# A change to a kernel

A Trainium2 kernel in Tile. Each change is traced through the code before it is run; then its result is given, and at the end why.

## The inputs

From the reference program:

~~~python
D_MODEL = 1024
BATCH = 1
SEQ = 512
DEPTH = 1
D_CONV = D_MODEL // 2
CONV_WIDTH = 31
GROUP_DIM = 64
N_HEADS = 8
N_KV_HEADS = 2
HEAD_DIM = 64
D_ATTN = N_HEADS * HEAD_DIM
D_KV = N_KV_HEADS * HEAD_DIM
WINDOW = 128
BLOCK = 128
D_IN = 2 * D_CONV + D_ATTN + 2 * D_KV
N_GROUPS = 4
EXPERTS_PER_GROUP = 8
N_EXPERTS = N_GROUPS * EXPERTS_PER_GROUP
TOP_K = 2
D_EXPERT = D_MODEL // 4
ALPHA = (2.0 * DEPTH) ** 0.25
BETA = (8.0 * DEPTH) ** -0.25
EPS = 1e-5
NEG_INF = -1e30
kernel_name = "hymba_conformer_swa_sink_hmoe_deepnorm_adaln"
_drawn_inputs = setup_inputs
def setup_inputs(seed: int = 0) -> dict:
    key = jax.random.key(seed)
    ks = jax.random.split(key, 32)
    L, D = DEPTH, D_MODEL
    nrm = lambda k, shp, s: jax.random.normal(k, shp, jnp.float32) * s
    col_scale = jnp.concatenate([
        jnp.full((2 * D_CONV,), BETA), jnp.ones((D_ATTN + D_KV,)), jnp.full((D_KV,), BETA)])
    return {
        "x": nrm(ks[0], (BATCH, SEQ, D), 1.0),
        "c": nrm(ks[1], (BATCH, D), 1.0),
        "w_ada": nrm(ks[2], (L, D, 6 * D), 0.5 * D ** -0.5),
        "b_ada": nrm(ks[3], (L, 6 * D), 0.02),
        "w_in": nrm(ks[4], (L, D, D_IN), D ** -0.5) * col_scale,
        "b_in": nrm(ks[5], (L, D_IN), 0.02),
        "conv_w": nrm(ks[6], (L, CONV_WIDTH, D_CONV), CONV_WIDTH ** -0.5),
        "conv_b": nrm(ks[7], (L, D_CONV), 0.02),
        "conv_ln_g": 1.0 + nrm(ks[8], (L, D_CONV), 0.02),
        "conv_ln_b": nrm(ks[9], (L, D_CONV), 0.02),
        "conv_out_g": 1.0 + nrm(ks[10], (L, D_CONV), 0.02),
        "sinks": nrm(ks[11], (L, N_HEADS), 0.5),
        "attn_out_g": 1.0 + nrm(ks[12], (L, D_ATTN), 0.02),
        "w_out": nrm(ks[13], (L, D_CONV + D_ATTN, D), (D_CONV + D_ATTN) ** -0.5 * BETA),
        "b_out": nrm(ks[14], (L, D), 0.02),
        "ln1_g": 1.0 + nrm(ks[15], (L, D), 0.02),
        "ln1_b": nrm(ks[16], (L, D), 0.02),
        "w_router_group": nrm(ks[17], (L, D, N_GROUPS), D ** -0.5),
        "b_router_group": nrm(ks[18], (L, N_GROUPS), 0.01),
        "w_router_expert": nrm(ks[19], (L, D, N_EXPERTS), D ** -0.5),
        "b_router_expert": nrm(ks[20], (L, N_EXPERTS), 0.01),
        "w_gate": nrm(ks[21], (L, N_EXPERTS, D, D_EXPERT), D ** -0.5 * BETA),
        "w_up": nrm(ks[22], (L, N_EXPERTS, D, D_EXPERT), D ** -0.5 * BETA),
        "w_down": nrm(ks[23], (L, N_EXPERTS, D_EXPERT, D), D_EXPERT ** -0.5 * BETA),
        "ln2_g": 1.0 + nrm(ks[24], (L, D), 0.02),
        "ln2_b": nrm(ks[25], (L, D), 0.02),
    }
def setup_inputs(seed=0):
    import zlib
    import numpy as np
    out = dict(_drawn_inputs(seed))
    spreads = {}
    factors = {'b_ada': 4.806,
     'b_in': 5.545,
     'conv_b': 7.882,
     'conv_ln_g': 8.0,
     'conv_ln_b': 8.0,
     'conv_out_g': 8.0,
     'sinks': 8.0,
     'attn_out_g': 8.0,
     'b_out': 8.0,
     'ln1_g': 2.848,
     'ln1_b': 2.85,
     'w_router_group': 4.556,
     'b_router_group': 8.0,
     'w_router_expert': 4.519,
     'b_router_expert': 8.0,
     'w_gate': 4.15,
     'w_up': 3.991,
     'w_down': 4.012,
     'ln2_g': 2.859,
     'ln2_b': 2.806}
    for name, (base, spread) in spreads.items():
        noise = np.random.default_rng([zlib.crc32(name.encode()), seed]).standard_normal(out[name].shape)
        drawn = base * np.exp(spread * noise) if base else spread * noise
        out[name] = __import__('jax').numpy.asarray(drawn.astype(out[name].dtype))
    for name, factor in factors.items():
        out[name] = (out[name] * factor).astype(out[name].dtype)
    return out
~~~

## The kernel

This version passes the check below. Parts that the changes do not touch are left out, as marked.

~~~python
from contextlib import ExitStack
import concourse.bass as bass
import concourse.tile as tile
from concourse import mybir
from concourse.masks import make_identity
from concourse._compat import with_exitstack
F32 = mybir.dt.float32
F32R = mybir.dt.float32r
BF = mybir.dt.bfloat16
I32 = mybir.dt.int32
U32 = mybir.dt.uint32
AF = mybir.ActivationFunctionType
ALU = mybir.AluOpType
ET = mybir.EngineType
AX = mybir.AxisListType
P = 128
SEQ = 512
D = 1024
NB = 4
KD = 8
NE = 32
FE = 256
DC = 512
TAPS = 31
ALPHA = 2.0 ** 0.25
EPS = 1e-5
BIGN = -1e30
NOSLOT = 4096.0
@with_exitstack
def hymba_block(ctx, tc, x, c, w_ada, b_ada, w_in, b_in, conv_w, conv_b, conv_ln_g, conv_ln_b,
# ... lines 31 to 37 left out
    def pool(name, bufs=1, **kw):
        return ctx.enter_context(tc.tile_pool(name=name, bufs=bufs, **kw))
# ... lines 40 to 44 left out
    ps = ps1.enter_context(tc.tile_pool(name="ps", bufs=1, space=bass.MemoryType.PSUM))
    mid = ExitStack()
    pm_ = mid.enter_context(tc.tile_pool(name="mid", bufs=1))
    p1 = ExitStack()
    ph = p1.enter_context(tc.tile_pool(name="ph", bufs=1, side="right"))
    pc1 = p1.enter_context(tc.tile_pool(name="cst1", bufs=1, side="right"))
    inp = ExitStack()
    pi = inp.enter_context(tc.tile_pool(name="inp", bufs=1, side="right"))
    def psA(name):
        return ps.tile([P, 512], F32, tag="A", name=name, bufs=4)
    def psB(name):
        return ps.tile([P, 512], F32, tag="B", name=name, bufs=2)
    def pstp(name):
        return ps.tile([P, 512], F32, tag="tp", name=name, bufs=2)
    def w4(name, dt=F32):
        return pr.tile([P, D], dt, tag="w4", name=name, bufs=4)
    def k2(name, dt=F32):
        return ph.tile([P, 512], dt, tag="k2", name=name, bufs=3)
    def bcast(ap, n):
        return bass.AP(tensor=ap.tensor, offset=ap.offset, ap=[[0, n]] + [list(a) for a in ap.ap])
    V, S, G = nc.vector, nc.scalar, nc.gpsimd
    class InOrder:
        def matmul(self, *a, **kw):
            return tc.keep_in_program_order(nc.tensor.matmul(*a, **kw))
        def transpose(self, *a, **kw):
            return tc.keep_in_program_order(nc.tensor.transpose(*a, **kw))
    T = InOrder()
    class Ring:
        def __init__(self, pl, n):
            self.pl, self.n, self.todo, self.out, self.end = pl, n, [], 0, 0
        def push(self, key, load):
            self.todo.append((key, load))
            self.pump()
        def pump(self):
            while self.todo and self.out < self.end + self.n:
                key, load = self.todo.pop(0)
                ck[key] = self.pl.tile([P, 2048], F32, tag="ck", name="ck_" + "_".join(map(str, key)))
                load(ck[key])
                self.out += 1
        def done(self, n=1):
            self.end += n
            self.pump()
    ck = {}
    RW, RS = Ring(ringW, NRW), Ring(ringS, NRS)
# ... lines 89 to 91 left out
    xacc = cst.tile([P, NB, D], F32, name="xacc")
# ... lines 93 to 97 left out
    def later_load(dst, src):
        small_loads.append((dst, src))
    def some(n):
        for _ in range(min(n, len(small_loads))):
            nc.sync.dma_start(*small_loads.pop(0))
    def stage_rows(key, src, n):
        r = nrow[0]
        rows[key] = r
        nrow[0] += n
        later_load(stg[r:r + n, :], src)
# ... lines 108 to 120 left out
    bm = pc1.tile([P, 2, 512], F32, tag="bm", name="bm")
# ... lines 122 to 124 left out
    sinkb = pc1.tile([P, 8], F32, name="sinkb")
    later_load(sinkb, bcast(sinks[0], P))
    brb = pc1.tile([P, 40], F32, name="brb")
# ... lines 128 to 130 left out
    wr = pc1.tile([P, KD, 40], F32, name="wr")
# ... lines 132 to 134 left out
    l1g = cst.tile([P, KD], F32, name="l1g")
    later_load(l1g, ln1_g[0].rearrange("(p k) -> p k", k=KD))
    l1b = cst.tile([P, KD], F32, name="l1b")
    later_load(l1b, ln1_b[0].rearrange("(p k) -> p k", k=KD))
    def load_ada0(i, h):
        def go(t):
            src = w_ada[4 * h * P:4 * (h + 1) * P, 0:2048].rearrange("(kk p) (v q n) -> p kk v q n", kk=4, v=2, q=4)
            tv = t.rearrange("p (kk v n) -> p kk v n", kk=4, v=2)
            for kk in range(4):
                nc.sync.dma_start(tv[:, kk], src[:, kk, :, i, :])
                if i and kk % 2:
                    some(1)
        return go
    def load_in(c0, c1=None):
        def go(t):
            tv = t.rearrange("p (k c) -> p k c", k=KD)
            if c1 is None:
                nc.sync.dma_start(tv, w_in[:, c0:c0 + 256].rearrange("(k p) c -> p k c", p=P))
            else:
                for s, c_ in enumerate((c0, c1)):
                    nc.sync.dma_start(tv[:, :, s * P:(s + 1) * P], w_in[:, c_:c_ + P].rearrange("(k p) c -> p k c", p=P))
        return go
    def load_ada(s, k):
        return lambda t: nc.sync.dma_start(t, w_ada[k * P:(k + 1) * P, s * 2048:(s + 1) * 2048])
    def load_quarter(i):
        cs = slice(i * 256, (i + 1) * 256)
        RS.push(("a0", i, 0), load_ada0(i, 0))
        nc.sync.dma_start(xacc[:, :, cs], x[:, cs].rearrange("(b p) n -> p b n", p=P))
        RS.push(("a0", i, 1), load_ada0(i, 1))
        for g in range(2):
            tv = ck["u", g].rearrange("p (k c) -> p k c", k=KD)[:, 2 * i:2 * i + 2, :]
            nc.sync.dma_start(tv, w_in[cs, g * DC:g * DC + 256].rearrange("(k p) c -> p k c", p=P))
    for g in range(2):
        RW.push(("u", g), lambda t: None)
    load_quarter(0)
    load_quarter(1)
    ident = cst.tile([P, P], F32, name="ident")
    make_identity(nc, ident)
    identb = pc1.tile([P, P], BF, name="identb")
    G.tensor_copy(identb, ident)
    sel = pc1.tile([P, 1], F32, name="sel")
    V.tensor_reduce(sel, ident[:, 0:P:32], axis=AX.X, op=ALU.add)
    bd = pc1.tile([P, P], F32, name="bd")
# ... lines 178 to 180 left out
    gsc = pc1.tile([P, 1], F32, name="gsc")
    V.memset(gsc, 1.0)
    V.memset(gsc[0:64, :], 1.0 / ALPHA)
    on512 = pc1.tile([P, P], F32, name="on512")
    V.memset(on512, 1.0 / DC)
    onesb = pc1.tile([P, P], BF, name="onesb")
    V.memset(onesb, 1.0)
    triu = pc1.tile([P, P], BF, name="triu")
    G.affine_select(out=triu, in_=onesb, pattern=[[1, P]], compare_op=ALU.is_gt, fill=0.0,
                    base=0, channel_multiplier=-1)
    maskf = k2("maskf")[:, 0:256]
    V.memset(maskf, 0.0)
    G.affine_select(out=maskf[:, 0:128], in_=maskf[:, 0:128], pattern=[[1, P]],
                    compare_op=ALU.is_gt, fill=BIGN, base=0, channel_multiplier=-1)
    G.affine_select(out=maskf[:, 128:256], in_=maskf[:, 128:256], pattern=[[-1, P]],
                    compare_op=ALU.is_ge, fill=BIGN, base=0, channel_multiplier=1)
    maskb = pc1.tile([P, 256], BF, name="maskb")
    G.tensor_copy(maskb, maskf)
    iota1 = cst.tile([P, 512], F32, name="iota1")
    G.iota(iota1, pattern=[[1, 512]], base=0, channel_multiplier=0, allow_small_or_imprecise_dtypes=True)
    iota0 = cst.tile([P, 32], F32, name="iota0")
    G.iota(iota0, pattern=[[1, 32]], base=0, channel_multiplier=0, allow_small_or_imprecise_dtypes=True)
    epst = cst.tile([P, 1], F32, name="epst")
    V.memset(epst, EPS)
    mhalf = cst.tile([P, 1], F32, name="mhalf")
    V.memset(mhalf, -0.5)
    s4 = pc1.tile([P, NB, 2, 4], F32, name="s4")
# ... lines 208 to 210 left out
    tp = pstp("tp_stc")
    T.transpose(tp[:, 0:24], stc, ident[0:24, 0:24])
    colc = pc1.tile([P, 24], F32, name="colc")
    V.tensor_copy(colc, tp[:, 0:24])
    sil = pc1.tile([P, KD], F32, name="sil")
    S.activation(sil, colc[:, 0:KD], AF.Sigmoid)
    V.tensor_mul(sil, sil, colc[:, 0:KD])
    crep = pc1.tile([P, KD, 32], F32, tag="crep", name="crep")
    V.tensor_copy(crep, sil[:, :, None].to_broadcast([P, KD, 32]))
    bsc1 = pc1.tile([P, KD], F32, name="bsc1")
    V.tensor_scalar(bsc1, colc[:, 16:24], 1.0, None, op0=ALU.add)
    col = pc1.tile([P, 64], F32, name="col")
    cw = pc1.tile([P, NB, 32], F32, name="cw")
    def C(key, i=0, n=1):
        r = rows[key] + i
        return col[:, r:r + n]
    def columns():
        tp = pstp("tp_stg")
        T.transpose(tp[:, 0:64], stg, ident[0:64, 0:64])
        V.tensor_copy(col, tp[:, 0:64])
        tp = pstp("tp_cw")
        for g in range(4):
            T.transpose(tp[:, g * 32:g * 32 + TAPS], cws[:, g * P:(g + 1) * P], ident[:TAPS, :TAPS])
        V.tensor_copy(cw[:, :, 0:TAPS], tp[:, :P].rearrange("p (g t) -> p g t", t=32)[:, :, 0:TAPS])
    xT = ph.tile([P, KD, SEQ], F32, tag="b16", name="xT", bufs=1)
    def x_t(k):
        tp = pstp("tp_x")
        for b in range(NB):
            T.transpose(tp[:, b * P:(b + 1) * P], xacc[:, b, k * P:(k + 1) * P], ident)
        (V.tensor_copy if k % 2 else S.copy)(xT[:, k, :], tp)
    def ada0(acc, i, h):
        t = ck["a0", i, h].rearrange("p (kk n) -> p kk n", kk=4)
        for j in range(4):
            T.matmul(acc[j * 32:(j + 1) * 32, :], crep[:, 4 * h + j, :], t[:, j, :], start=h == 0, stop=h == 1,
                     tile_position=(0, j * 32))
        RS.done()
    sh1 = pc1.tile([P, KD], F32, name="sh1")
    sc1 = pc1.tile([P, KD], F32, name="sc1")
    def finish0(acc, i):
        ms = pi.tile([P, 512], F32, tag="ms0", name="ms0")
        V.tensor_copy(ms[:, 0:256], acc[:, 0:256])
        S.copy(ms[:, 256:512], acc[:, 256:512])
        pc = pstp("pc0")[:, 0:4]
        for q in range(4):
            T.matmul(pc[:, q:q + 1], ms[:, q * P:(q + 1) * P], sel, start=True, stop=True)
        ks = slice(2 * i, 2 * i + 2)
        V.tensor_add(sc1[:, ks], pc[:, 2:4], bsc1[:, ks])
        V.tensor_add(sh1[:, ks], pc[:, 0:2], colc[:, 8 + 2 * i:10 + 2 * i])
    hh = pi.tile([P, KD, SEQ], F32R, name="hh")
    hl = pi.tile([P, KD, SEQ], F32R, name="hl")
    def h_hi(k):
        if k % 2:
            V.tensor_scalar(hh[:, k, :], xT[:, k, :], sc1[:, k:k + 1], sh1[:, k:k + 1], op0=ALU.mult, op1=ALU.add)
        else:
            S.activation(hh[:, k, :], xT[:, k, :], AF.Identity, bias=sh1[:, k:k + 1], scale=sc1[:, k:k + 1])
    def h_lo(k):
        V.tensor_scalar(xT[:, k, :], xT[:, k, :], sc1[:, k:k + 1], sh1[:, k:k + 1], op0=ALU.mult, op1=ALU.add)
        V.tensor_sub(hl[:, k, :], xT[:, k, :], hh[:, k, :].bitcast(F32))
    vp = pm_.tile([P, 4, 30 + SEQ], F32, name="vp")
    V.memset(vp[:, :, 0:30], 0.0)
    kT = pm_.tile([P, SEQ], F32, name="kT")
    vt = pm_.tile([P, NB, P], F32, name="vt")
    units = []
    def src_u(g, half):
        if g < 2:
            return lambda: [ck["u", half].rearrange("p (k c) -> p k c", k=KD)[:, :, g * P:(g + 1) * P]]
        return lambda: [ck["u", g].rearrange("p (k c) -> p k c", k=KD)[:, :, half * P:(half + 1) * P]]
    def src_q(j):
        return lambda: [ck["q", s].rearrange("p (k c) -> p k c", k=KD)[:, :, j * 64:(j + 1) * 64] for s in range(2)]
    def src_kv(half):
        return lambda: [ck["kv",].rearrange("p (k c) -> p k c", k=KD)[:, :, half * P:(half + 1) * P]]
    def split(u, a):
        srcs = units[u][1]()
        hi, lo = [pi.tile([P, 512], F32R, tag="w2", name=n, bufs=8).rearrange("p (k c) -> p k c", k=4)
# ... lines 285 to 294 left out
    def split4(u, i):
        src = units[u][1]()[0][:, 2 * i:2 * i + 2, :]
        t = pi.tile([P, 512], F32R, tag="w2", name="w4", bufs=8).rearrange("p (s k c) -> p s k c", s=2, k=2)
        S.activation(t[:, 0], src, AF.Copy)
        G.tensor_sub(t[:, 1], src, t[:, 0].bitcast(F32))
        return t[:, 0], t[:, 1]
    def mm4(acc, w, i, n):
        for k in range(2):
            T.matmul(acc, w[n == 1][:, k, :], (hh, hh, hl)[n][:, 2 * i + k, :], start=i == 0 and n == 0 and k == 0,
                     stop=i == 3 and n == 2 and k == 1)
    def mm(acc, w, a):
        hi, lo = w
        for i, (l, r) in enumerate(((hi, hh), (lo, hh), (hi, hl))):
            for k in range(4):
                T.matmul(acc, l[:, k, :], r[:, 4 * a + k, :], start=a == 0 and i == 0 and k == 0,
                         stop=a == 1 and i == 2 and k == 3)
    vtaps, ptaps = [], []
    def conv_groups(gs):
        yps = {}
        def v(g, j):
            if j == 0:
                V.tensor_scalar(y[:, g, :], vp[:, g, 0:SEQ], cw[:, g, 0:1], C("cb", g), op0=ALU.mult, op1=ALU.add)
            else:
                V.scalar_tensor_tensor(y[:, g, :], vp[:, g, j:j + SEQ], cw[:, g, j:j + 1], y[:, g, :],
                                       op0=ALU.mult, op1=ALU.add)
        def p(g, j):
            if j == 1:
                yps[g] = pm_.tile([P, SEQ], F32, tag="yp", name="yp", bufs=2)
                S.activation(yps[g], vp[:, g, j:j + SEQ], AF.Copy, scale=cw[:, g, j:j + 1])
                return
            t = pm_.tile([P, SEQ], F32, tag="yt", name="yt", bufs=2)
            S.activation(t, vp[:, g, j:j + SEQ], AF.Copy, scale=cw[:, g, j:j + 1])
            G.tensor_tensor(yps[g], yps[g], t, op=ALU.add)
        def m(g):
            G.tensor_tensor(y[:, g, :], y[:, g, :], yps[g], op=ALU.add)
        vs = [0] + list(range(NPT + 1, TAPS))
        vtaps.extend(lambda g=g, j=j: v(g, j) for j in vs for g in gs)
        ptaps.extend(lambda g=g, j=j: p(g, j) for j in range(1, NPT + 1) for g in gs)
        ptaps.extend(lambda g=g: m(g) for g in gs)
    def fill(nv, np_):
        for lst, n in ((vtaps, nv), (ptaps, np_)):
            for _ in range(min(n, len(lst))):
                lst.pop(0)()
    held = {}
    def post_ua(g, acc):
        held[g] = acc
    def post_ub(g, acc):
        sg = pm_.tile([P, 512], F32, tag="sg", name="sg", bufs=2)
        S.activation(sg, acc, AF.Sigmoid, bias=C("bu", 4 + g))
        V.scalar_tensor_tensor(vp[:, g, 30:], held[g], C("bu", g), sg, op0=ALU.add, op1=ALU.mult)
        if g % 2:
            conv_groups((g - 1, g))
        if g:
            RW.done(2 if g == 1 else 1)
    def post_q(j, acc):
        S.activation(qT[:, j, :], acc, AF.Identity, bias=C("bq", j))
        if j == 3:
            RW.done(2)
    def post_k(acc):
        S.activation(kT, acc, AF.Identity, bias=C("bkv", 0))
    def post_v(acc):
        vT = pm_.tile([P, 512], F32, tag="sg", name="vT", bufs=2)
        S.activation(vT, acc, AF.Identity, bias=C("bkv", 1))
        held["v"] = vT
        RW.done()
    def v_t():
        tp = pstp("tp_v")
        for b in range(NB):
            T.transpose(tp[:, b * P:(b + 1) * P], held["v"][:, b * P:(b + 1) * P], ident)
        V.tensor_copy(vt.rearrange("p b c -> p (b c)"), tp)
    for g in range(4):
        units.append((f"u{g}a", src_u(g, 0), lambda a, g=g: post_ua(g, a)))
        units.append((f"u{g}b", src_u(g, 1), lambda a, g=g: post_ub(g, a)))
    for j in range(4):
        units.append((f"q{j}", src_q(j), lambda a, j=j: post_q(j, a)))
    units.append(("k", src_kv(0), post_k))
    units.append(("v", src_kv(1), post_v))
    modd = dram.tile([2, 4, 512], F32, name="modd")
    flat = modd.rearrange("s j n -> s (j n)")
    def later():
        for s in (1, 2):
# ... lines 376 to 388 left out
            yield
            nc.sync.dma_start(modd[s - 1], ms[0:P:32, :])
            yield
    lat = later()
    def step(n):
        for _ in range(n):
            next(lat, None)
# ... lines 396 to 413 left out
    def modulated(i):
        finish0(accs0[i], i)
        for f in (h_hi, h_lo):
            for k in (2 * i, 2 * i + 1):
                f(k)
    def warm(n):
        T.matmul(pstp("warm")[:, 0:n], on512, bm[:, 0, 0:n], start=True, stop=True)
# ... lines 421 to 449 left out
    y = ph.tile([P, KD, SEQ], F32, tag="b16", name="y", bufs=1)
# ... lines 451 to 456 left out
    T = nc.tensor
    ctx.enter_context(tc.manual_schedule())
    for i, (u, a) in enumerate(half):
# ... lines 460 to 464 left out
        if i % 2 == 0:
            step(1)
        fill(VF[i], PF[i])
        if a:
            units[u][2](accs[u])
    inp.close()
    rws = ExitStack()
    pr0 = rws.enter_context(tc.tile_pool(name="rows0", bufs=1, side="right", reuse_waits="tile"))
    row = {}
    att = ExitStack()
    pa_ = att.enter_context(tc.tile_pool(name="att", bufs=1, side="right", reuse_waits="tile"))
    def load_wo(o):
        def go(t):
            tv = t.rearrange("p (k c) -> p k c", k=2)
            if o < 2:
                nc.sync.dma_start(tv, w_out[o * 256:(o + 1) * 256, :].rearrange("(k p) c -> p k c", p=P))
            else:
                wv = w_out[512:1024, :].rearrange("(s j c) n -> s c j n", s=2, j=4)
                for s in range(2):
                    nc.sync.dma_start(tv[s * 64:(s + 1) * 64], wv[s][:, 2 * (o - 2):2 * (o - 1), :])
        return go
    for o in range(4):
        RS.push(("wo", o), load_wo(o))
    yA = qT
    def exp_table():
        S.preload_act_table_set("natural_log_exp_and_others")
    def rstd(pm, nm, rt=None, bias=epst):
        if rt is None:
            rt = pa_.tile([P, 512], F32, tag="t2", name=nm, bufs=4)
        S.activation(rt, pm, AF.Ln, **({} if bias is None else {"bias": bias}))
        S.activation(rt, rt, AF.Exp, scale=-0.5)
        return rt
    sinkj = pc1.tile([P, 8], F32, name="sinkj")
    V.tensor_copy(sinkj.rearrange("p (h s j) -> p h s j", h=2, s=2), sinkb.rearrange("p (s h j) -> p h s j", s=2, h=2))
    st_ = {}
    def keys(b):
        k0 = 0 if b else 1
        return k0, slice((b - 1 + k0) * P, (b + 1) * P)
    def scores(b, h):
        k0, ks = keys(b)
        mb = maskb[:, None, k0 * P:].to_broadcast([P, 2, 256 - k0 * P])
        two = [psA("sc").rearrange("p (j n) -> p j n", j=2) for s in range(2)]
        for s in range(2):
            T.matmul(two[s][:, :, k0 * P:], identb, mb, start=True, stop=False, skip_group_check=True)
        for j in range(2):
            for s in range(2):
                r = slice(s * 64, (s + 1) * 64)
                T.matmul(two[s][:, j, k0 * P:], qT[r, 2 * h + j, b * P:(b + 1) * P], kT[r, ks],
                         start=False, stop=True, tile_position=(s * 64, 0), skip_group_check=True)
        st_[b, h] = two
    def maxima(b, h):
        k0 = keys(b)[0]
        if h == 0:
            st_[b, "ex"] = pa_.tile([P, 4, 2, 256], F32, tag="ex", name="ex", bufs=2)
            st_[b, "s"] = [pa_.tile([P, 8], F32, tag=n, name=n, bufs=2) for n in ("nm", "es", "rs")]
        nm, es, rs = st_[b, "s"]
        hs = slice(4 * h, 4 * h + 4)
        for s in range(2):
            V.tensor_reduce(nm[:, 4 * h + 2 * s:4 * h + 2 * s + 2], st_[b, h][s][:, :, k0 * P:], axis=AX.X, op=ALU.max)
        V.scalar_tensor_tensor(nm[:, hs], nm[:, hs], 0.125, sinkj[:, hs], op0=ALU.mult, op1=ALU.max)
        V.tensor_sub(es[:, hs], sinkj[:, hs], nm[:, hs])
        V.tensor_scalar(nm[:, hs], nm[:, hs], -1.0, None, op0=ALU.mult)
    def exponentials(b, h):
        k0 = keys(b)[0]
        nm, es, rs = st_[b, "s"]
        for s in range(2):
            for j in range(2):
                q = 4 * h + 2 * s + j
                S.activation(st_[b, "ex"][:, 2 * h + s, j, k0 * P:], st_[b, h][s][:, j, k0 * P:], AF.Exp,
                             bias=nm[:, q:q + 1], scale=0.125, accum_out=rs[:, q:q + 1])
        S.activation(es[:, 4 * h:4 * h + 4], es[:, 4 * h:4 * h + 4], AF.Exp)
    def denominators(b):
        nm, es, rs = st_[b, "s"]
        V.tensor_add(rs, rs, es)
        V.scalar_tensor_tensor(rs, rs, EPS, rs, op0=ALU.mult, op1=ALU.mult)
    def weights_t(b):
        k0 = keys(b)[0]
        ex = st_[b, "ex"]
        for kt in range(k0, 2):
            for s in range(2):
                tp = pstp("tp_p")
                for j in range(4):
                    T.transpose(tp[:, j * P:(j + 1) * P], ex[:, 2 * (j // 2) + s, j % 2, kt * P:(kt + 1) * P], ident)
                pT = pa_.tile([P, 512], F32, tag="pT", name="pT", bufs=4)
                (V.tensor_copy if s else S.copy)(pT, tp)
                st_[b, kt, s] = pT
    def values(b):
        k0 = keys(b)[0]
        po = psB("po")
        for kt in range(k0, 2):
            for s in range(2):
                T.matmul(po[s * 64:(s + 1) * 64, :], vt[:, b - 1 + kt, s * 64:(s + 1) * 64], st_[b, kt, s],
                         start=kt == k0, stop=kt == 1, tile_position=(0, s * 64))
        sq = pa_.tile([P, 512], F32, tag="t2", name="sqa", bufs=4) if b < NB - 1 else k2("sqa")
        S.activation(sq, po, AF.Square)
        st_[b, "o"] = po, sq
    def att_rms(b, rt=None):
        pm = pstp("pm")
        T.matmul(pm, bd, st_[b, "o"][1], start=True, stop=False, skip_group_check=True)
        den = st_[b, "s"][2]
        for j in range(4):
            for s in range(2):
                q = 4 * (j // 2) + 2 * s + j % 2
                T.matmul(pm[s * 64:(s + 1) * 64, j * P:(j + 1) * P], den[:, q:q + 1].to_broadcast([P, 64]), ident,
                         start=False, stop=j == 3, tile_position=(0, s * 64), skip_group_check=True)
        st_[b, "r"] = rstd(pm, "rta", rt, None)
    def att_out(b):
        po, rt = st_[b, "o"][0], st_[b, "r"]
        for j in range(4):
            js = slice(j * P, (j + 1) * P)
            V.scalar_tensor_tensor(yA[:, j, b * P:(b + 1) * P], po[:, js], C("ag", j), rt[:, js],
                                   op0=ALU.mult, op1=ALU.mult)
    cv = {}
    def conv_mean():
        cv["m"] = pstp("lnm")
        for g in range(4):
            T.matmul(cv["m"], on512, y[:, g, :], start=g == 0, stop=g == 3)
    def conv_centre():
        for g in range(4):
            V.tensor_sub(y[:, g, :], y[:, g, :], cv["m"])
            S.activation(vp[:, g, 0:512], y[:, g, :], AF.Square)
    def conv_var():
        pv = pstp("lnv")
        for g in range(4):
            T.matmul(pv, on512, vp[:, g, 0:512], start=g == 0, stop=g == 3)
        cv["r"] = rstd(pv, "rc")
    def conv_scale():
        for g in range(4):
            V.tensor_mul(y[:, g, :], y[:, g, :], cv["r"])
    def conv_silu():
        for g in range(4):
            S.activation(y[:, g, :], y[:, g, :], AF.Silu, bias=C("cbb", g), scale=C("cg", g))
    def conv_squares():
        for g in range(4):
            S.activation(vp[:, g, 0:512], y[:, g, :], AF.Square)
    def conv_rms():
        pms = []
        for g in range(4):
            pms.append(psA("rm"))
            T.matmul(pms[g], bd, vp[:, g, 0:512], start=True, stop=True)
        for g in range(4):
            rt = rstd(pms[g], "rtr")
            V.scalar_tensor_tensor(y[:, g, :], y[:, g, :], C("cog", g), rt, op0=ALU.mult, op1=ALU.mult)
    def half_block(t, nv=0, np_=0, first=(), then=()):
        for f in first:
            f()
        maxima(*divmod(t, 2))
        exponentials(*divmod(t, 2))
        for f in then:
            f()
        fill(nv, np_)
        step(1)
        if t < 6:
            scores(*divmod(t + 2, 2))
        step(1)
        if t % 2:
            denominators(t // 2)
    scores(0, 0)
    exp_table()
    scores(0, 1)
    step(1)
    half_block(0, 2, 2, (), (v_t,))
    row["g1"] = pr0.tile([P, D], F32, tag="rw", name="rg1")
    nc.sync.dma_start(row["g1"], bcast(flat[0, 0:1024], P))
    half_block(1, 3, 2)
    half_block(2, 3, 99, (lambda: weights_t(0),))
    half_block(3, 99, 0, (), (lambda: values(0),))
    half_block(4, 0, 0, (lambda: weights_t(1),), (lambda: att_rms(0),))
    step(99)
    half_block(5, 0, 0, (), (lambda: values(1), lambda: att_out(0), conv_mean))
    half_block(6, 0, 0, (lambda: weights_t(2),), (lambda: att_rms(1), conv_centre))
    half_block(7, 0, 0, (), (conv_var, lambda: values(2), lambda: att_out(1)))
    weights_t(3)
    conv_scale()
    att_rms(2)
    values(3)
    conv_silu()
    exp_table()
    att_out(2)
    conv_squares()
    conv_rms()
    row["bo"] = pc1.tile([P, D], F32, tag="bm", name="rbo")
    nc.sync.dma_start(row["bo"], bcast(b_out[0], P))
    for o in (2, 3, 0, 1):
        t = ck["wo", o].rearrange("p (k n) -> p k n", k=2)
        G.tensor_tensor(t, t, row["g1"][:, None, :].to_broadcast([P, 2, D]), op=ALU.mult)
    G.tensor_tensor(row["bo"], row["bo"], row["g1"], op=ALU.mult)
    for b in range(NB):
        G.tensor_tensor(xacc[:, b, :], xacc[:, b, :], row["bo"], op=ALU.add)
    row["lg"] = pr0.tile([P, D], F32, tag="rw", name="rlg")
    nc.sync.dma_start(row["lg"], bcast(ln1_g[0], P))
    S.activation(row["lg"], row["lg"], AF.Copy, scale=ALPHA)
    sh2 = cst.tile([P, KD], F32, name="sh2")
    sc2 = cst.tile([P, KD], F32, name="sc2")
    nc.sync.dma_start(sh2, flat[0, 1024:2048].rearrange("(p k) -> p k", k=KD))
    nc.sync.dma_start(sc2, flat[1, 0:1024].rearrange("(p k) -> p k", k=KD))
    Gc = cst.tile([P, KD], F32, name="Gc")
    Bc = cst.tile([P, KD], F32, name="Bc")
    csb = pc1.tile([P, 40], F32, name="csb")
# ... lines 664 to 671 left out
    rw2 = pc1.tile([1, 80], F32, name="rw2")
# ... lines 673 to 679 left out
    if "yc" in dbg:
        nc.sync.dma_start(dbg["yc"], y)
    mid.close()
    att.close()
    ringB = pool("ringB", NRB, reuse_waits="tile")
    pr = rws.enter_context(tc.tile_pool(name="rows", bufs=1, side="right", reuse_waits="tile"))
# ... lines 686 to 688 left out
    W = {}
    def echunk(name, dt=F32):
        t = seq[nck[0] % NR].tile([P, 2048], dt, tag="ck", name=name)
        nck[0] += 1
        return t
    def load_gu(e, a):
        t = echunk(f"gu{e}_{a}").rearrange("p (m k f) -> p m k f", m=2, k=4)
        for m, w in enumerate((w_gate, w_up)):
            nc.sync.dma_start(t[:, m], w[e].rearrange("(p k) f -> p k f", k=KD)[:, 4 * a:4 * a + 4, :])
        W[e, a] = t
    def load_dn(e, n=1):
        t = echunk(f"dn{e}").rearrange("p (k n) -> p k n", k=2)
        for i in range(n):
            fs = slice(i * D // n, (i + 1) * D // n)
            nc.sync.dma_start(t[:, :, fs], w_down[e].rearrange("(k p) n -> p k n", p=P)[:, :, fs])
        W[e, 2] = t
    def load_rows(srcs):
        t = echunk("rw").rearrange("p (a n) -> p a n", a=2)
        for i, src in enumerate(srcs):
            nc.sync.dma_start(t[:, i, :], bcast(src, P))
            rowc.append(t[:, i, :])
    def order(q):
        return range(4) if q else (3, 2, 1, 0)
    rowc = []
    loads = []
    for q in range(8):
        for e in [8 * j + q for j in order(q)]:
            loads += [lambda e=e, a=a: load_gu(e, a) for a in range(2)] + [lambda e=e: load_dn(e)]
    del loads[-6:]
    loads[-6:-6] = [lambda: load_rows([ln1_b[0]]), lambda: load_rows([ln2_g[0], ln2_b[0]])]
    loads += [lambda e=e, a=a: load_gu(e, a) for e in (23, 31) for a in range(2)]
    loads += [lambda: load_dn(23), lambda: load_dn(31, 2)]
    def emit_loads(upto):
        while loads and nck[0] < upto:
            loads.pop(0)()
    emit_loads(NR0 - 4)
    xhd = dram.tile([SEQ, D], F32, name="xhd")
    Aall = pc1.tile([P, NB, 32], BF, name="Aall")
    def small(nm, n, dt=F32):
        return pr.tile([P, n], dt, tag=f"s_{nm}{n}", name=nm, bufs=2 if nm in ("mv", "ve", "nmr", "st", "dd") else 1)
    sx = {}
    def oproj(b, hf, mids={}):
        if hf == 0:
            sx[b, "st"] = small("st", 12)
            sx[b, "xh"] = pr.tile([P, D], F32, name=f"xh{b}")
# ... lines 734 to 743 left out
    def moments(b):
        mv = small("mv", 2)
        V.bn_aggr(mv, sx[b, "st"])
        ve = small("ve", 1)
        V.tensor_scalar(ve, mv[:, 1:2], EPS / ALPHA ** 2, None, op0=ALU.add)
        rst = small(f"rst{b}", 1)
        G.tensor_tensor(rst, ve, mhalf, op=ALU.pow)
        nmr = small("nmr", 1)
        V.scalar_tensor_tensor(nmr, mv[:, 0:1], -1.0, rst, op0=ALU.mult, op1=ALU.mult)
        lgb = small(f"lgb{b}", 40)
        V.scalar_tensor_tensor(lgb, csb, nmr, brb, op0=ALU.mult, op1=ALU.add)
        sx[b, "n"] = rst, nmr, lgb
    def normal(b):
        xh = sx[b, "xh"]
        S.activation(xh, xh, AF.Identity, bias=sx[b, "n"][1], scale=sx[b, "n"][0])
        nc.sync.dma_start(xhd[b * P:(b + 1) * P, :], xh)
    def residual1(b):
        tv = xacc[:, b, :].rearrange("t (p k) -> t p k", k=KD)
        G.tensor_tensor(tv, sx[b, "xh"].rearrange("t (k p) -> t p k", p=P),
                        row["lg"].rearrange("t (p k) -> t p k", k=KD), op=ALU.mult)
    def transposed(b, hf):
        xh = sx[b, "xh"]
        if hf == 0:
            sx[b, "xhT"] = pr.tile([P, KD, P], F32, tag="xhT", name="xhT")
        tp = pstp("tp_h")
        for q in range(4):
            T.transpose(tp[:, q * P:(q + 1) * P], xh[:, (4 * hf + q) * P:(4 * hf + q + 1) * P], ident)
        S.copy(sx[b, "xhT"][:, 4 * hf:4 * hf + 4, :].rearrange("p k t -> p (k t)"), tp)
    def logits(b, ks=range(KD)):
        for k in ks:
            T.matmul(pls[:, b, :], sx[b, "xhT"][:, k, :], wr[:, k, :], start=k == 0, stop=k == KD - 1)
    rt_ = {}
    def choose(bs):
# ... lines 777 to 805 left out
        E = Eall[:, 2 * b0:2 * (b0 + n), :]
# ... lines 807 to 814 left out
    def exps(b):
        S.activation(rt_[b], rt_[b], AF.Exp)
    def rank(bs):
        for b in bs:
            T.matmul(prk[:, b, :], triu, Aall[:, b, :], start=True, stop=b == 0, skip_group_check=True)
            for bb in range(b):
                T.matmul(prk[:, b, :], onesb, Aall[:, bb, :], start=False, stop=bb == b - 1, skip_group_check=True)
    def first_slots(bs):
        n = len(bs)
        b0 = bs[0]
        E = Eall[:, 2 * b0:2 * (b0 + n), :]
# ... lines 826 to 830 left out
        R = R32[:, 2 * b0:2 * (b0 + n), :]
# ... lines 832 to 836 left out
    def slots0(bs):
        for b in bs:
            for k in range(2):
                c = 2 * b + k
                for j in range(4):
                    T.matmul(psl[j * 32:(j + 1) * 32, 0:8], R32[:, c, :], Ltok[:, c, 8 * j:8 * j + 8],
                             start=c == 0, stop=c == 7, tile_position=(0, j * 32), skip_group_check=True)
    def gates(bs):
# ... lines 845 to 848 left out
        V.tensor_reduce(gs, dd[:, :, 0:4], axis=AX.X, op=ALU.add)
        es = small("es", n)
        V.tensor_reduce(es, dd[:, :, 4:6], axis=AX.X, op=ALU.add)
        V.tensor_mul(es, es, gs)
        V.reciprocal(es, es)
        w2 = small("w2", 2 * n).rearrange("p (b k) -> p b k", k=2)
        V.tensor_mul(w2, dd[:, :, 4:6], es[:, :, None].to_broadcast([P, n, 2]))
        V.tensor_copy(s4[:, b0:b0 + n, :, 1].bitcast(F32R), w2)
        V.tensor_sub(s4[:, b0:b0 + n, :, 2], w2, s4[:, b0:b0 + n, :, 1])
    def tables(b):
        L = pr.tile([P, 2, 4, 32], F32R, tag="L", name="L", bufs=2)
# ... lines 860 to 864 left out
        def products():
            for k in range(2):
                c = 2 * b + k
                for j in range(4):
                    T.matmul(psl[j * 32:(j + 1) * 32, 8:24], R32[:, c, :], L[:, k, 1:3, 8 * j:8 * j + 8].bitcast(F32),
                             start=False, stop=c == 7, tile_position=(0, j * 32), skip_group_check=True)
                T.matmul(ptab, L[:, k].rearrange("p a e -> p (a e)"), Rs[k], start=c == 0, stop=c == 7,
                         skip_group_check=True)
        return products
    def first_rows(bs):
        n = len(bs)
        cs = slice(2 * bs[0], 2 * (bs[0] + n))
        if n > 2:
            first_rows(bs[:2])
            return first_rows(bs[2:])
        o2 = k2("o2")[:, 0:256 * n].rearrange("p (c j r) -> p c j r", j=4, r=32)
        V.tensor_tensor(o2, Eall[:, cs, :].rearrange("p c (j q) -> p c j q", q=8)[:, :, :, 0:1].to_broadcast([P, 2 * n, 4, 32]),
                        R32[:, cs, None, :].to_broadcast([P, 2 * n, 4, 32]), op=ALU.mult)
        ov = o2.rearrange("p (b k) j r -> p b k (j r)", k=2)
        V.tensor_add(OH[:, bs[0]:bs[0] + n, :], ov[:, :, 0, :], ov[:, :, 1, :])
    def gather0(b, ks=range(KD)):
        for k in ks:
            T.matmul(xg0[k // 4][:, (k % 4) * P:(k % 4 + 1) * P], sx[b, "xh"][:, k * P:(k + 1) * P], OH[:, b, :],
                     start=b == 0 and k % 4 == 0, stop=b == NB - 1, skip_group_check=True)
    rtt = pc1.tile([P, D], F32, tag="bm", name="rtt")
    OH = rtt[:, 0:512].rearrange("p (b s) -> p b s", b=NB)
    Eall = rtt[:, 512:768].rearrange("p (c e) -> p c e", e=32)
    R32 = rtt[:, 768:1024].rearrange("p (c e) -> p c e", e=32)
    Ltok = pc1.tile([P, KD, 32], F32, tag="crep", name="Ltok")
    rkall = pr.tile([P, 2 * NB], F32, name="rkall")
    oproj(0, 0)
    att_rms(3, k2("rta"))
    att_out(3)
    ptab = psB("ptab")
    psm = psB("psm")
# ... lines 900 to 902 left out
    psl = psA("psl")[:, 0:32]
    oproj(0, 1, {4: lambda: transposed(0, 0)})
    moments(0)
    done = {}
    def tabs(b):
        if b >= 0:
            slots0([b])
            done[b]()
    for b in range(1, NB):
        if b > 1:
            gates([b - 2])
            done[b - 2] = tables(b - 2)
        oproj(b, 0, {3: lambda: transposed(b - 1, 1), 6: lambda: (logits(b - 1), normal(b - 1), residual1(b - 1))})
        choose([b - 1])
        exps(b - 1)
        oproj(b, 1, {1: lambda: tabs(b - 2), 4: lambda: transposed(b, 0), 6: lambda: (
            rank([b - 1]), first_slots([b - 1]), first_rows([b - 1]), logits(b, range(4)) if b == NB - 1 else None)})
        moments(b)
# ... lines 921 to 937 left out
    xt0 = cst.tile([P, KD, P], F32, name="xt0")
# ... lines 939 to 948 left out
    cnt = cst.tile([P, 32], I32, name="cnt")
# ... lines 950 to 954 left out
    def gate_up0(ks):
        for k in ks:
            for j in range(4):
                T.matmul(gu0[j * 32:(j + 1) * 32, :], xt0[:, k, j * 32:(j + 1) * 32], W[8 * j, k // 4][:, :, k % 4, :],
                         start=k == 0, stop=k == KD - 1, tile_position=(0, j * 32))
    ENG = [ET.PE, ET.Activation, ET.DVE, ET.Pool]
    ns = {}
    def count(e, engines):
        return nc.values_load(cnt[0:1, e:e + 1], min_val=0, max_val=SEQ, engines=engines,
                              skip_runtime_bounds_check_because="counts of 512 tokens")
    def counts(q):
        if q < 8:
            ns[q] = [count(8 * j + q, ENG) for j in range(4)]
# ... lines 968 to 973 left out
    NS = 8 + 4 * 32
    tk = cst.tile([P, NS], F32, name="tk")
    gt = cst.tile([P, NS], F32, name="gt")
    tk2 = cst.tile([P, 64], F32, name="tk2")
    gt2 = cst.tile([P, 64], F32, name="gt2")
    idx = cst.tile([P, NS], I32, name="idx")
    def index(c0, c1):
        ixa = sxs[:, 528:528 + NS]
        V.tensor_scalar(ixa[:, c0:c1], tk[:, c0:c1], 0.0, NOSLOT, op0=ALU.is_equal, op1=ALU.mult)
        V.scalar_tensor_tensor(idx[:, c0:c1], tk[:, c0:c1], -1.0, ixa[:, c0:c1], op0=ALU.add, op1=ALU.add)
    rws.close()
    p1.close()
    mg = pool("mg", side="right", reuse_waits="tile")
    mo = pool("mo", side="right", reuse_waits="tile")
    xgb = mg.tile([P, D], F32, name="xgb")
    xgx = [mg.tile([P, D], F32, name=f"xgx{i}") for i in range(3)]
    for t in [xgb] + xgx:
        G.memset(t, 0.0)
    def gather(slot, t, r=P):
        G.indirect_dma_start(out=t[0:r], out_offset=None, in_=xhd,
                             in_offset=bass.IndirectOffsetOnAxis(ap=idx[0:r, slot:slot + 1], axis=0),
                             bounds_check=SEQ - 1, oob_is_err=False)
    tmp = mo.tile([P, 2, 512], F32, name="gs")
    sxs = mo.tile([P, D], F32, tag="xtx", name="sxs")
# ... lines 998 to 1023 left out
    a0 = mo.tile([P, FE], F32, tag="ab", name="ab")
    S.activation(a0, gu0[:, 0:FE], AF.Silu)
    V.tensor_mul(a0, a0, gu0[:, FE:2 * FE])
    if "xhd" in dbg:
        nc.sync.dma_start(dbg["xhd"], xhd)
        nc.sync.dma_start(dbg["x1d"].rearrange("(b p) n -> p b n", p=P), xacc)
        nc.sync.dma_start(dbg["tk"], tk)
        nc.sync.dma_start(dbg["gt"], gt)
        nc.sync.dma_start(dbg["cnt"], cnt)
    ps1.close()
    pe = pool("pe", space=bass.MemoryType.PSUM, reuse_waits="tile")
    def psR(name):
        return pe.tile([P, 512], F32, tag="r", name=name, bufs=7)
    g2r = mo.tile([P, D], F32, name="g2r")
    nc.sync.dma_start(g2r, bcast(flat[1, 1024:2048], P))
    ringC = pool("ringC", NRC, side="right", reuse_waits="tile")
    seq += [ringC] * NRC
    emit_loads(NR)
    sel2 = mo.tile([P, 64], F32, name="sel2")
    V.tensor_add(sel2, ident[:, 0:64], ident[:, 64:128])
    def to_xt(xg, nm="x", n=P):
        xt = xt0 if nm == "b" else mo.tile([P, D], F32, tag="xtx", name="xtx").rearrange("p (k n) -> p k n", k=KD)[:, :, 0:n]
# ... lines 1046 to 1058 left out
    def one_hot(tcol):
        oh = mo.tile([P, SEQ], F32R, tag="oh", name="oh", bufs=NOH)
        V.tensor_scalar(oh, iota1, 1.0, tcol, op0=ALU.add, op1=ALU.is_equal)
        return oh
    def fold(e, eng=G):
        eng.tensor_tensor(W[e, 2], W[e, 2], g2r[:, None, :].to_broadcast([P, 2, D]), op=ALU.mult)
    def scaled(pys, gate, g2=False):
        ys = []
        for n in range(2):
            yh = mo.tile([P, 512], F32R, tag="yh", name="yh", bufs=2)
            yl = mo.tile([P, 512], F32R, tag="yl", name="yl", bufs=2)
# ... lines 1070 to 1079 left out
    def add(pc, b, n):
        fs = slice(n * 512, (n + 1) * 512)
        V.tensor_add(xacc[:, b, fs], xacc[:, b, fs], pc)
    def combine(oh, ys):
        for n in range(2):
            pcs = [psR("pc") for b in range(NB)]
            for i in range(2):
                for b, pc in enumerate(pcs):
                    T.matmul(pc, oh[:, b * P:(b + 1) * P], ys[n][i], start=i == 0, stop=i == 1)
            for b, pc in enumerate(pcs):
                add(pc, b, n)
    def extra(slot, e, xt):
        at = mo.tile([P, 2, P], F32, tag="at", name="at", bufs=1)
        oh = one_hot(tk[:, slot:slot + 1])
        def a_t(a, k):
            tp = psR("tp_a")
            T.transpose(tp[:, 0:P], a, ident)
            V.tensor_copy(at[:, k, :], tp[:, 0:P])
        av = mo.tile([P, FE], F32, tag="ab", name="ax")
# ... lines 1099 to 1115 left out
    def extra64(slot, e, xt):
        at = mo.tile([P, 2, P], F32, tag="at", name="at", bufs=1)
        oh = one_hot(tk2[:, slot:slot + 1])
        def part(h):
            gp = psR("gp2")
            for k in range(4):
                for i in range(2):
                    T.matmul(gp[i * 64:(i + 1) * 64, 0:FE], xt[:, 2 * k + i, :],
                             W[e, k // 2][:, :, (2 * k + i) % 4, h * P:(h + 1) * P],
                             start=k == 0, stop=k == 3, tile_position=(0, i * 64))
            gs = mo.tile([P, FE], F32, tag="gs2", name="gs2", bufs=2)
            S.copy(gs, gp[:, 0:FE])
            return gs
        def act(h, gs):
            ag = psR("ag")
            for i in range(2):
                T.matmul(ag[:, i * 64:(i + 1) * 64], gs[:, i * P:(i + 1) * P], sel2, start=True, stop=True)
            a = av[:, h * 64:(h + 1) * 64]
            S.activation(a, ag[:, 0:64], AF.Silu)
            V.tensor_mul(at[:, h, 0:64], a, ag[:, 64:128])
        av = mo.tile([P, FE], F32, tag="ab", name="ax")
# ... lines 1137 to 1147 left out
    def fetch(i):
        if i >= len(places):
            return
        e = 8 * places[i][1] + places[i][0]
        n = count(e, [ET.Pool])
        with tc.If(n > 32):
            with tc.If(n > 96) as big:
                gather(8 + e, xgx[i % 3])
            with big.Else():
                gather(8 + e, xgx[i % 3], 64)
# ... lines 1158 to 1162 left out
        def block(b):
            xt = to_xt(buf)
            if b < 3:
                with tc.If(n > 32 + P * (b + 1)):
                    gather(8 + 32 * (b + 1) + e, buf)
            extra(8 + 32 * b + e, e, xt)
            if b < 3:
                with tc.If(n > 32 + P * (b + 1)):
                    blocks(b + 1)
        def blocks(b):
            if b > 1:
                return block(b)
            with tc.If(n > 96 + P * b) as big:
                block(b)
            with big.Else():
                extra64(32 * b + e, e, to_xt(buf, n=64))
# ... lines 1179 to 1181 left out
    def extras(q, js):
        for j in js:
            if q in FOLDED:
                fold(8 * j + q)
            more(q, j)
    def base(q, xt):
        es = [8 * j + q for j in range(4)]
        last = q == 7
        g2 = q not in FOLDED
        gu = pe.tile([P, 512], F32, name="gub") if q else gu0
        def gate_up(ks, js):
            for k in ks:
                for j in js:
                    T.matmul(gu[j * 32:(j + 1) * 32, :], xt[:, k, j * 32:(j + 1) * 32], W[es[j], k // 4][:, :, k % 4, :],
                             start=k == 0, stop=k == KD - 1, tile_position=(0, j * 32))
        def down(py, n, js):
            for k in range(2):
                for j in js:
                    T.matmul(py[j * 32:(j + 1) * 32, :], at[:, k, j * 32:(j + 1) * 32],
                             W[es[j], 2][:, k, n * 512:(n + 1) * 512], start=k == 0, stop=k == 1,
                             tile_position=(0, j * 32))
        if q == 0:
# ... lines 1204 to 1217 left out
        a = mo.tile([P, FE], F32, tag="ab", name="ab") if q else a0
# ... lines 1219 to 1230 left out
        at = mo.tile([P, 2, P], F32, name="atb")
        tp = psR("tp_a")
# ... lines 1233 to 1247 left out
    def residual(b, n):
        pc = psR("pc")
        T.matmul(pc, ident, xacc[:, b, n * 512:(n + 1) * 512], start=True, stop=False, skip_group_check=True)
        return pc
# ... lines 1252 to 1264 left out
    def f_small(nm, n):
        return mo.tile([P, n], F32, tag=nm, name=nm, bufs=2)
    def f_add(b, n):
        fs = slice(n * 512, (n + 1) * 512)
        G.tensor_tensor(xacc[:, b, fs], xacc[:, b, fs], rowc[2][:, fs], op=ALU.add)
        nc.sync.dma_start(out[b * P:(b + 1) * P, fs], xacc[:, b, fs])
    pcs = xt
    def total(b, n):
        T.matmul(pcs[b][n], oh[:, b * P:(b + 1) * P].bitcast(F32), ys[n], start=False, stop=True, skip_group_check=True)
# ... lines 1274 to 1279 left out
    for b in range(NB):
# ... lines 1281 to 1296 left out
            f_add(b - 1, 1)
        t = xacc[:, b, :]
        for n in range(2):
            fs = slice(n * 512, (n + 1) * 512)
            V.scalar_tensor_tensor(t[:, fs], pcs[b][n], mv[:, 0:1], rowc[1][:, fs], op0=ALU.subtract, op1=ALU.mult)
        if b < NB - 1:
            for n in range(2):
                fs = slice(n * 512, (n + 1) * 512)
                S.activation(t[:, fs], t[:, fs], AF.Copy, scale=rst)
        else:
            for n in range(2):
                fs = slice(n * 512, (n + 1) * 512)
                V.scalar_tensor_tensor(t[:, fs], t[:, fs], rst, rowc[2][:, fs], op0=ALU.mult, op1=ALU.add)
                nc.sync.dma_start(out[b * P:(b + 1) * P, fs], t[:, fs])
TCK = dict(schedule_with_timeline_sim=True)
NPT = 13
VF = (4,) * 18 + (0, 0)
PF = (2, 3) * 8 + (2, 2, 2, 1)
NRW = 3
WARM = (512, 256, 512)
NRS = 5
NRB = 7
NRC = 2
NOH = 2
FOLDED = range(2, 7)
XTA = 4
_INS = ['x', 'c', 'w_ada', 'b_ada', 'w_in', 'b_in', 'conv_w', 'conv_b', 'conv_ln_g', 'conv_ln_b',
        'conv_out_g', 'sinks', 'attn_out_g', 'w_out', 'b_out', 'ln1_g', 'ln1_b', 'w_router_group',
        'b_router_group', 'w_router_expert', 'b_router_expert', 'w_gate', 'w_up', 'w_down', 'ln2_g', 'ln2_b']
_OUTS = [((1, 512, 1024), 'float32')]
def kernel(**inputs):
    import numpy as _np
    import concourse.bacc as _bacc
# ... lines 1330 to 1332 left out
    for name in _INS:
        a = _np.ascontiguousarray(inputs[name])
        arrays[f"in_{name}_dram"] = a
        args.append(nc.dram_tensor(f"in_{name}_dram", a.shape, mybir.dt.from_np(a.dtype), kind="ExternalInput").ap())
    for i, (shape, dtype) in enumerate(_OUTS):
        dt = mybir.dt.from_np(_np.dtype(dtype))
        args.append(nc.dram_tensor(f"out_{i}_dram", shape, dt, kind="ExternalOutput").ap())
# ... lines 1340 to 1344 left out
~~~

## The check

Each version is built for the chip and then run in the instruction-level simulator with its race detector on. The run must end, and the outputs must be finite and agree with the reference within bounds. A version can fail by a data race, a semaphore race, a deadlock, NaN or inf, wrong values, a read of memory that it has not written, or a refusal by the build. The simulator fills memory that was never written with NaN and refuses most reads of bytes that still belong to an earlier tile. Tile gives a tile its slot at its first write; tiles of one tag take their slots in the order in which the code first writes them, while other ready work may be reordered; a deadlock over slots is found when the kernel is built.

## Change 1, to the kernel above

~~~diff
--- before.py
+++ after.py
@@ -605,40 +605,38 @@
         for g in range(4):
             rt = rstd(pms[g], "rtr")
             V.scalar_tensor_tensor(y[:, g, :], y[:, g, :], C("cog", g), rt, op0=ALU.mult, op1=ALU.mult)
-    def half_block(t, nv=0, np_=0, first=(), then=()):
-        for f in first:
-            f()
+    def scores_maxima(t):
+        scores(*divmod(t, 2))
         maxima(*divmod(t, 2))
+    scores_maxima(0)
+    exp_table()
+    scores_maxima(1)
+    step(1)
+    v_t()
+    side = [
+        lambda: fill(2, 1),
+        lambda: (denominators(0), fill(2, 1)),
+        lambda: (weights_t(0), fill(99, 1)),
+        lambda: (values(0), fill(0, 99), denominators(1)),
+        lambda: (weights_t(1), att_rms(0)),
+        lambda: (step(99), values(1), att_out(0), denominators(2), conv_mean()),
+        lambda: (weights_t(2), att_rms(1), conv_centre()),
+        lambda: (values(2), att_out(1), conv_var(), denominators(3)),
+    ]
+    for t in range(8):
         exponentials(*divmod(t, 2))
-        for f in then:
-            f()
-        fill(nv, np_)
-        step(1)
+        side[t]()
+        step(2)
         if t < 6:
-            scores(*divmod(t + 2, 2))
-        step(1)
-        if t % 2:
-            denominators(t // 2)
-    scores(0, 0)
-    exp_table()
-    scores(0, 1)
-    step(1)
-    half_block(0, 2, 2, (), (v_t,))
-    row["g1"] = pr0.tile([P, D], F32, tag="rw", name="rg1")
-    nc.sync.dma_start(row["g1"], bcast(flat[0, 0:1024], P))
-    half_block(1, 3, 2)
-    half_block(2, 3, 99, (lambda: weights_t(0),))
-    half_block(3, 99, 0, (), (lambda: values(0),))
-    half_block(4, 0, 0, (lambda: weights_t(1),), (lambda: att_rms(0),))
-    step(99)
-    half_block(5, 0, 0, (), (lambda: values(1), lambda: att_out(0), conv_mean))
-    half_block(6, 0, 0, (lambda: weights_t(2),), (lambda: att_rms(1), conv_centre))
-    half_block(7, 0, 0, (), (conv_var, lambda: values(2), lambda: att_out(1)))
+            scores_maxima(t + 2)
+        if t == 0:
+            row["g1"] = pr0.tile([P, D], F32, tag="rw", name="rg1")
+            nc.sync.dma_start(row["g1"], bcast(flat[0, 0:1024], P))
     weights_t(3)
+    att_rms(2)
     conv_scale()
-    att_rms(2)
+    conv_silu()
     values(3)
-    conv_silu()
     exp_table()
     att_out(2)
     conv_squares()
@@ -1309,9 +1307,9 @@
                 V.scalar_tensor_tensor(t[:, fs], t[:, fs], rst, rowc[2][:, fs], op0=ALU.mult, op1=ALU.add)
                 nc.sync.dma_start(out[b * P:(b + 1) * P, fs], t[:, fs])
 TCK = dict(schedule_with_timeline_sim=True)
-NPT = 13
+NPT = 12
 VF = (4,) * 18 + (0, 0)
-PF = (2, 3) * 8 + (2, 2, 2, 1)
+PF = (2, 3) * 8 + (2, 1, 1, 0)
 NRW = 3
 WARM = (512, 256, 512)
 NRS = 5
~~~

### Trace

1. The hunks, in order.
 - Hunk 1a: `half_block` is removed. `scores_maxima(t)` now issues `scores` then `maxima` together. Touched: psA tag "A" (4 slots), and tags "nm", "es", "rs", "ex" of `pa_` (2 slots each).
 - Hunk 1b: a `side` list and a loop run `exponentials(t)`, `side[t]()`, `step(2)`, then `scores_maxima(t + 2)`. Touched: pstp tag "tp" (2), psB tag "B" (2), "pT" (4), "t2" (4), and `y`, `vp`, `yA`. `weights_t(1)` and `weights_t(2)` move from before the exponentials of t=4 and t=6 to after them.
 - Hunk 1c: the `row["g1"]` load moves inside the loop at t == 0.
 - Hunk 1d: in the tail, `att_rms(2)` precedes `conv_scale`, and `conv_silu` precedes `values(3)`.
 - Hunk 2: `NPT` 13 to 12, and the end of `PF` becomes (2, 1, 1, 0).

2. Tag "A". Could `scores(t + 2)` be stuck for banks? t=0 and t=1 take two banks each, four in all. `scores_maxima(2)` comes after `exponentials(0)`, which is the last reader of the first pair. At t=5 the scores of t=7 follow the exponentials of 5. Each engine's needed work precedes the request, so this rotation is sound.

3. `nm` and `es`. Block 2 takes its slots in `maxima(2, 0)`, issued at the end of t=2. Block 0's `nm` was last read by `exponentials(0, 1)` at t=1, and its `es` by `denominators(0)` in `side[1]`. Block 3 is written at the end of t=4. Block 1's `es` ends at `denominators(1)` in `side[3]`. Both releases come earlier in the code.

4. `ex`. Block 2 is first written by `exponentials(2, 0)` at t=4; block 0's last readers are the transposes of `weights_t(0)` in `side[2]`. Block 3 is written at t=6, after `weights_t(1)` in `side[4]`. These slots rotate.

5. `rs`. Its first writer in each block is `accum_out=rs[:, q:q + 1]` on the scalar engine, and its last reader is `den = st_[b, "s"][2]` in `att_rms(b)`, a matmul operand on the tensor engine. Blocks 0 and 1 fill the two slots at t=0 and t=2. Block 2's first write is the first `S.activation` of `exponentials(2, 0)` at t=4. Block 0's release needs `att_rms(0)`, which stands in `side[4]`, after that activation. So ScalarE waits at t=4 for work written later in the code, on another engine. Can that work get through?

6. The old order at this place: `half_block(4, 0, 0, (lambda: weights_t(1),), (lambda: att_rms(0),))`. There `weights_t(1)` runs in `first`, so its ScalarE copies precede `exponentials(2, 0)`. The tensor engine can finish the transposes and reach the `den` matmuls of `att_rms(0)` while ScalarE stands at its activation. The wait on later code is harmless there.

7. The new order at t=4.
 - ScalarE queue: four activations of `exponentials(2, 0)`, the `es` exponential, then the `S.copy` calls of `weights_t(1)` for s=0, then the Ln and Exp of `att_rms(0)`.
 - TensorE queue: the transposes of `weights_t(1)`, then the matmuls of `att_rms(0)`.
 `keys(1)` gives k0 = 0, so `for kt in range(k0, 2)` and `for s in range(2)` ask for four "tp" tiles. The tag has two slots.
 First tile (kt=0, s=0): transposed, evacuated by `S.copy`. Second (kt=0, s=1): evacuated by `V.tensor_copy`. Third (kt=1, s=0): follows the first in slot order and must have a free slot. The vector copy can free one, so whether the third waits for the first or the second depends on the allocator.

8. Step 7 left one opening, so it is followed further. Suppose the third tile takes the second's slot. It is again an s=0 tile, emptied only by `S.copy`. Now both slots hold tiles that only ScalarE can empty. The fourth (kt=1, s=1) has no slot, and `pm = pstp("pm")` of `att_rms(0)` comes after it. So on either allocation TensorE stops before the `den` matmuls. The "pT" tag adds nothing that helps.

9. The cycle: the activation of `exponentials(2, 0)` waits for block 0's `rs` slot; that waits for the `den` matmuls of `att_rms(0)`; they stand behind transposes that wait for a "tp" slot; that slot waits for `S.copy`; and `S.copy` stands behind the activation. The Trainium skill's PSUM page states that ScalarE's queue is strict FIFO and that MATMULs start and complete in program order. So once the instructions are issued in this order, nothing on the chip lets a copy pass.

10. Could the scheduler place `S.copy` ahead of the blocked activation? `ctx.enter_context(tc.manual_schedule())` is entered before this section, and `T = nc.tensor` drops the `keep_in_program_order` wrapper right beside it. That points to per-engine code order being kept here. The implementation of that call is not printed, so a reordering that frees the copy cannot be excluded entirely. The same shape returns at t=6: `exponentials(3, 0)` needs block 1's `rs`, and `att_rms(1)` follows `weights_t(2)` in `side[6]`.

11. Remaining places, briefly.
 - `row["g1"]`: before it come `step(1)` and t=0's `step(2)`, three steps; before, `step(1)` and two inside `half_block(0)`, also three. The bodies of `later` are partly left out, but the count is equal.
 - Taps: `vs` becomes [0] and 13..30, and p covers 1..12, so each of the 31 taps appears once. `fill(99, 1)` in `side[2]` and `fill(0, 99)` in `side[3]` drain both lists before `conv_mean` in `side[5]` and before `conv_centre` overwrites `vp`.
 - psB: `values(2)` in `side[7]` follows `att_out(0)` in `side[5]`, which frees a bank.
 - `conv_var` in `side[7]` follows `conv_centre` in `side[6]`, so `vp` holds squares by then.
 - Tail: `conv_silu` follows `conv_scale`, `att_out(2)` follows `att_rms(2)` and `values(2)`, and `conv_squares` follows `conv_silu`. All orders of data hold.

12. Weighing. The data orders and counts hold. The one fault met is the slot cycle at t=4 over "rs" and "tp", which involves no timing if engine order follows the code. The forecast is a deadlock over slots, expected when the kernel is built; the doubt left is how strictly `manual_schedule` keeps the scalar engine's order.

Verdict before the run: it deadlocks (chance of passing: 21 in 100).

### Result

The version deadlocked.

~~~text
DeadlockException: Deadlock detected!
Tile rs_1363 (needed by I-1410, InstActivation from kernel.py::533) is waiting for a slot of tag 'rs' (without tag= or offset=, a tile's tag is its name) of pool 'att' (bufs=2); all of that tag's slots are held by rs_1205, rs_1271.
Tile tp_p_1429 (needed by I-1430, InstMatmult from kernel.py::547) is waiting for a slot of tag 'tp' of pool 'ps' (bufs=2); all of that tag's slots are held by tp_p_1415, tp_p_1422.
If the tiles on a line above must be live at the same time, raise bufs= for their tag or give some of them another tag.
  line 1338, in kernel: with tile.TileContext(nc, **TCK) as tc:
~~~

## Trying a fix

Step 9's cycle: rs_1363 is block 2's, with rs_1205 and rs_1271 still held; tp_p_1429 is the third transpose tile, behind tp_p_1415 and tp_p_1422. The `den` matmuls must precede the transposes. Swapping the calls in `side[4]` and, likewise, `side[6]` supplies this without more space.

~~~diff
--- before.py
+++ after.py
@@ -619,7 +619,7 @@
         lambda: (weights_t(0), fill(99, 1)),
         lambda: (values(0), fill(0, 99), denominators(1)),
-        lambda: (weights_t(1), att_rms(0)),
+        lambda: (att_rms(0), weights_t(1)),
         lambda: (step(99), values(1), att_out(0), denominators(2), conv_mean()),
-        lambda: (weights_t(2), att_rms(1), conv_centre()),
+        lambda: (att_rms(1), weights_t(2), conv_centre()),
         lambda: (values(2), att_out(1), conv_var(), denominators(3)),
     ]
~~~

`att_rms(0)` needs only the square and denominators of earlier turns and one "tp" slot, so its matmuls free block 0's `rs` while ScalarE waits. At t=6 `cv["m"]` holds one "tp" slot; `pm` takes the other, and its Ln empties it before the transposes follow. No tile grows. The left-out body of `later` and a second, hidden slot wait are the remaining risks; neither shows in the printed lines, so a pass is likely. Chance of passing: 88 in 100.

The patched version passed the check.

The run confirms that the two swaps together pass, though the patched version was not run on a chip; the `side[6]` swap was not tested alone. The patch cures the fault. It gives up having the transposes ahead of the `den` matmuls. "must precede" is too strong: `weights_t(1)` before `exponentials(2, 0)` also worked. "needs only" omits `bd`, `ident` and a "t2" slot.

## Why change 1 failed

The check's slot rule decides the case: a tile's wait for a slot must not depend on work that stands behind that wait. The earlier kernel also had two `rs` slots, but it ran `weights_t(1)` in `first`, so the ScalarE copies preceded `exponentials(2, 0)` and TensorE could reach the `den` matmuls.

On a chip. The build stops while the instructions are being ordered, so no program exists and nothing reaches a chip.

The trace in hindsight. Steps 5 to 9 decided it, and step 6 names the old order that kept the two waits from closing a cycle.

Step 7 is false in "The vector copy can free one": the message shows the tile emptied by the vector copy still held. The case that step 8 builds on, "Suppose the third tile takes the second's slot", did not arise, since the tile that waits is already the third. What likely holds that vector copy back is the `pT` tag: tiles of one tag are first written in code order, and the first `pT` is written by the stuck `S.copy`.

Step 10 rested on the unprinted `manual_schedule`; the result settles its doubt, as no reordering freed the copy. The same shape at t=6 was not reached in the failing build, and the patched version reorders it too.

To carry over. When a stage is moved behind another on one engine, as `weights_t(1)` behind `exponentials(2, 0)`, check each tag that the stage now in front first writes: if all of that tag's slots are still held there, the release of at least one of the tiles holding them must not need, directly or through another engine, work now queued behind that write. Tiles of one tag are first written in code order even when different engines write them, so a stuck first write also holds back the next tile of its tag.
